# A change to a kernel

A Trainium2 kernel in raw Bass. Each change is traced through the code before it is run; then its result is given, and at the end why.

## The inputs

From the reference program:

~~~python
D_MODEL = 1024
BATCH = 1
SEQ = 512
DEPTH = 1
DEC_BATCH = 1
DEC_SEQ = 32
PAST_LEN = 512
CHUNK = 64
Q_BLOCK = 128
EPS = 1e-6
NEG = -1e30
H_A = 8
DK_A = 64
DV_A = 2 * DK_A
H_B = 8
DK_B = 64
DV_B = 64
N_BUCKETS = 32
MAX_DIST = 128
N_BRANCH = 2
N_KEYS = 128
N_EXPERTS = N_KEYS * N_KEYS
PEER_HEADS = 8
PEER_TOPK = 16
D_QUERY = 256
PEER_BLOCK = 256
QA_W = H_A * 2 * DK_A
KA_W = H_A * 2 * DK_A
VA_W = H_A * DV_A
QB_W = H_B * DK_B
KB_W = H_B * DK_B
VB_W = H_B * DV_B
F_W = H_B
G_W = N_BRANCH * D_MODEL
PROJ_WIDTH = QA_W + KA_W + VA_W + QB_W + KB_W + VB_W + F_W + G_W
kernel_name = "diff_fox_peer_streaming_encoder_step"
_drawn_inputs = setup_inputs
def setup_inputs(seed: int = 0) -> dict:
    key = jax.random.key(seed)
    ks = jax.random.split(key, 26)
    f32 = jnp.float32
    def nrm(k, shape, scale):
        return jax.random.normal(k, shape, f32) * scale
    return {
        "x_prompt": nrm(ks[0], (BATCH, SEQ, D_MODEL), 1.0),
        "x_sample": nrm(ks[1], (DEC_BATCH, DEC_SEQ, D_MODEL), 1.0),
        "cache_a_k": nrm(ks[2], (DEPTH, DEC_BATCH, PAST_LEN, H_A, 2, DK_A), 1.0),
        "cache_a_v": nrm(ks[3], (DEPTH, DEC_BATCH, PAST_LEN, H_A, DV_A), 1.0),
        "cache_b_k": nrm(ks[4], (DEPTH, DEC_BATCH, PAST_LEN, H_B, DK_B), 1.0),
        "cache_b_v": nrm(ks[5], (DEPTH, DEC_BATCH, PAST_LEN, H_B, DV_B), 1.0),
        "cache_b_logf": jax.nn.log_sigmoid(3.0 + nrm(ks[6], (DEPTH, DEC_BATCH, PAST_LEN, H_B), 0.5)),
        "rel_bias": nrm(ks[7], (N_BUCKETS, H_A), 0.5),
        "w_in": nrm(ks[8], (DEPTH, D_MODEL, PROJ_WIDTH), D_MODEL ** -0.5),
        "b_f": 3.0 + nrm(ks[9], (DEPTH, H_B), 0.5),
        "lam_q1": nrm(ks[10], (DEPTH, DK_A), 0.1),
        "lam_k1": nrm(ks[11], (DEPTH, DK_A), 0.1),
        "lam_q2": nrm(ks[12], (DEPTH, DK_A), 0.1),
        "lam_k2": nrm(ks[13], (DEPTH, DK_A), 0.1),
        "subln_g": 1.0 + nrm(ks[14], (DEPTH, DV_A), 0.05),
        "w_pa": nrm(ks[15], (DEPTH, VA_W, D_MODEL), VA_W ** -0.5),
        "w_pb": nrm(ks[16], (DEPTH, VB_W, D_MODEL), VB_W ** -0.5),
        "w_o": nrm(ks[17], (DEPTH, D_MODEL, D_MODEL), D_MODEL ** -0.5),
        "norm1_g": 1.0 + nrm(ks[18], (DEPTH, D_MODEL), 0.05),
        "norm2_g": 1.0 + nrm(ks[19], (DEPTH, D_MODEL), 0.05),
        "peer_wq": nrm(ks[20], (DEPTH, D_MODEL, PEER_HEADS * D_QUERY), D_MODEL ** -0.5),
        "peer_subkeys": nrm(ks[21], (DEPTH, PEER_HEADS, 2, N_KEYS, D_QUERY // 2), (D_QUERY // 2) ** -0.5),
        "peer_u": nrm(ks[22], (DEPTH, N_EXPERTS, D_MODEL), D_MODEL ** -0.5),
        "peer_v": nrm(ks[23], (DEPTH, N_EXPERTS, D_MODEL), PEER_HEADS ** -0.5),
        "final_g": 1.0 + nrm(ks[24], (D_MODEL,), 0.05),
    }
def setup_inputs(seed=0):
    import zlib
    import numpy as np
    out = dict(_drawn_inputs(seed))
    spreads = {}
    factors = {'cache_b_logf': 4.621, 'lam_q1': 6.36}
    for name, (base, spread) in spreads.items():
        noise = np.random.default_rng([zlib.crc32(name.encode()), seed]).standard_normal(out[name].shape)
        drawn = base * np.exp(spread * noise) if base else spread * noise
        out[name] = __import__('jax').numpy.asarray(drawn.astype(out[name].dtype))
    for name, factor in factors.items():
        out[name] = (out[name] * factor).astype(out[name].dtype)
    return out
~~~

## The kernel

This version passes the check below. Parts that the changes do not touch are left out, as marked.

~~~python
import math
from contextlib import ExitStack
import concourse.bass as bass
import numpy as np
from concourse import mybir
F32 = mybir.dt.float32
I32 = mybir.dt.int32
U32 = mybir.dt.uint32
ALU = mybir.AluOpType
ACT = mybir.ActivationFunctionType
AX = mybir.AxisListType
P = 128
D = 1024
# ... lines 14 to 19 left out
HEADS = 8
# ... lines 21 to 25 left out
CHUNK = 64
EPS = 1e-6
NEG = -1e30
LAMBDA_INIT = 0.8 - 0.6 * math.exp(-0.3 * 0)
TOPK = 16
SLOTS = HEADS * TOPK
N_KEYS = 128
PC = 16
CW = 256
WBUFS = 3
RING = 6
# ... lines 37 to 42 stand in the diff
REL = 384
QA, KA, VA, QB, KB, VB, FL, GL = 0, 1024, 2048, 3072, 3584, 4096, 4608, 4616
PROJ = [("f", FL, 0)]
PROJ += [("qa", QA + c, c // P) for c in range(0, 1024, CW)]
PROJ += [("qb", QB + c, c // P) for c in range(0, 512, CW)]
PROJ += [("g", GL + c, c // P) for c in range(0, 2048, CW)]
PROJ += [("ka", KA + c, c // P) for c in range(0, 1024, CW)]
PROJ += [("kb", KB + c, c // P) for c in range(0, 512, CW)]
PROJ += [("va", VA + c, c) for c in range(0, 1024, CW)]
PROJ += [("vb", VB + c, c) for c in range(0, 512, CW)]
CHUNKS = len(PROJ)
GROUPS = [(0,), (1, 2, 3, 4)]
LATER = 10
ZSTAGES = 4
FINISHED = 4
def rows_of(t):
    return P if t < TILES - 1 else DEC
def keys_of(t):
    return P * (t + 1) if t < TILES - 1 else NTOK
STEPS = [[v] for v in range(8)] + [[v, v + 1] for v in range(8, 16, 2)]
# ... lines 63 to 72 stand in the diff
    return (2 * v, 2 * v + 1) if v < 8 else (v + 8,)
def weight_items(event):
    what, i, p = event
    if what == "project":
        return [PROJ[p][:2]]
    if what != "front":
        return []
# ... lines 80 to 88 stand in the diff
    if what == "project":
        return 12.0
    if p == 0:
        return 12.0 if i == TILES - 1 else 4.0
    if ATTEND <= p < NORM_O:
# ... lines 94 to 104 stand in the diff
        part = []
        while n < len(todo) and (b == turns - 1 or done < total * (b + 1) / turns):
            part.append(todo[n])
            done += cost(todo[n])
            n += 1
        out.append(part)
    return out
def make_plan():
    plan = [("norm_h", 0, 0), ("turn_h", 0, 0), ("lambdas", 0, 0)]
    for i in range(HEADS):
        plan += [("project", 0, i), ("toeplitz", i, 0)]
# ... lines 116 to 130 left out
    for t in range(TILES - 1):
        ahead = [("project", 1, n) for n in range(early, CHUNKS)] if t == 0 else []
        ahead += [("front", t + 1, p) for p in range(PIECES)]
        parts = spread(ahead, weight_of, SLOTS // HALF - FINISHED)
        for b in range(SLOTS // HALF):
# ... lines 136 to 151 left out
UNITS, SAVES = {}, {}
# ... lines 153 to 158 left out
    UNITS[_g, CHUNKS], SAVES[_g, CHUNKS] = _n, _m
PLAN = make_plan()
WEIGHTS = [item for event in PLAN for item in weight_items(event)]
def landed_counts():
    count, out = [0] * WBUFS, []
    for n, (kind, _) in enumerate(WEIGHTS):
        count[n % WBUFS] += 32 if kind == "f" else 16
        out.append(count[n % WBUFS])
    return out
LANDED = landed_counts()
# ... lines 169 to 176 stand in the diff
ADDERS = adder_counts()
def v_adds(who, s):
    return max([count for name, count in ADDERS[:s] if name == who], default=0)
def bucket_table():
    half, exact = N_BUCKETS // 2, N_BUCKETS // 4
    rel = np.arange(REL) - 255
    n = np.abs(rel)
    nf = np.maximum(n, 1).astype(np.float32)
    large = exact + (np.log(nf / np.float32(exact)) / np.float32(math.log(MAX_DIST / exact))
                     * np.float32(half - exact)).astype(np.int32)
# ... lines 187 to 197 left out
class FrontArea:
    def __init__(self, M):
        self.oa = M[:, 0:1024]
        self.ob = M[:, 1024:1536]
        self.oaT = M[:, 1536:2560].rearrange("p (k q) -> p k q", k=8)
# ... lines 203 to 207 left out
        self.xres = M[:, 5120:6144]
        self.mT = M[:, 0:1024].rearrange("p (k q) -> p k q", k=8)
        self.ybg = M[:, 1024:1152]
        self.xbT = M[:, 1536:2560].rearrange("p (k q) -> p k q", k=8)
        self.pqT = M[:, 3072:5120].rearrange("p (k q) -> p k q", k=16)
        self.sc = M[:, 0:2048].rearrange("p (k q) -> p k q", k=PC)
        self.cand = M[:, 3072:5120].rearrange("p (h a b) -> p h a b", h=HEADS, a=TOPK)
        self.onehot = M[:, 0:2048].rearrange("p (s a) -> p s a", a=TOPK)
        self.top1 = M[:, 5120:5376].rearrange("p (k s) -> p k s", k=PC)
        self.ix1 = M[:, 5376:5632].bitcast(U32).rearrange("p (k s) -> p k s", k=PC)
        self.ixf = M[:, 5632:5888].rearrange("p (k s) -> p k s", k=PC)
# ... lines 219 to 224 left out
def build(nc, d):
    with ExitStack() as ctx:
        def sb(name, shape, dt=F32):
            return ctx.enter_context(nc.sbuf_tensor(name, shape, dt))
        def sem(name):
            return ctx.enter_context(nc.semaphore(name))
        def psum(name, n):
            return ctx.enter_context(nc.psum_tensor(name, [P, n], F32))
        ring_all = sb("ring", [P, RING * 2 * D])
        ring = ring_all[:, :].rearrange("p (r n) -> p r n", r=RING)
# ... lines 235 to 240 left out
        wbuf = sb("wbuf", [P, WBUFS, KT, CW])
        bias = sb("bias", [P, HEADS, 2 * P])
        x2 = sb("x2", [P, D])
# ... lines 244 to 246 left out
        ident = sb("ident", [P, P])
        causal = sb("causal", [P, P])
        sel32 = sb("sel32", [P, DEC])
        iota16 = sb("iota16", [P, TOPK])
        colg1 = sb("colg1", [P, KT])
        colsub = sb("colsub", [P, 1])
        lams = sb("lams", [P, 8])
        decay = sb("decay", [16, 12])
        bfcol = sb("bfcol", [16, 1])
        ckey = sb("ckey", [16, NTOK])
# ... lines 257 to 263 stand in the diff
        stage = sb("stage", [P, STAGES, BLOCK], I32)
        gw = sb("gw", [P, 2, SLOTS])
        dots = sb("dots", [P, RING])
        gel = sb("gel", [P, RING])
        diag = sb("diag", [P, DIAGS, P])
        nmax = sb("nmax", [P, 24])
        rsum = sb("rsum", [P, 24])
        rinv = sb("rinv", [P, 24])
        coef = sb("coef", [P, 8])
        sst = sb("sst", [P, 16])
# ... lines 274 to 285 left out
        ones_g, cscan_g = (vsum[0:16, i * most:(i + 1) * most] for i in range(2))
# ... lines 287 to 296 left out
        def fa(t):
            return front_t if t else front0
        ps_all = psum("ps", 1024)
        ps = [ps_all[:, 0:512], ps_all[:, 512:1024]]
# ... lines 301 to 306 left out
        w_used = sem("w_used")
# ... lines 308 to 340 left out
        maxed = sem("maxed")
        exped = sem("exped")
        merged_maps = sem("merged_maps")
        turned = sem("turned")
        turn_stored = sem("turn_stored")
        tail_stored = sem("tail_stored")
        pv_done = sem("pv_done")
        o_stored = sem("o_stored")
        oa_normed = sem("oa_normed")
        o_turned = sem("o_turned")
# ... lines 351 to 356 stand in the diff
        x2_stored = sem("x2_stored")
        xb_ready = sem("xb_ready")
        xb_turned = sem("xb_turned")
        xbT_stored = sem("xbT_stored")
        pq_mm = sem("pq_mm")
        pq_stored = sem("pq_stored")
        sc_mm = sem("sc_mm")
        sc_stored = sem("sc_stored")
        g_shift = sem("g_shift")
        g_exp = sem("g_exp")
        route_ready = sem("route_ready")
        packed = sem("packed")
        staged = [sem(f"staged{i}") for i in range(STAGES)]
        slot_free = sem("slot_free")
        row_landed = [sem(f"row_landed{r}") for r in range(RING)]
        seeded = sem("seeded")
        dotted = sem("dotted")
        gelued = sem("gelued")
        coef_set = sem("coef_set")
        v_added = sem("v_added")
        v_added_dve = sem("v_added_dve")
        coefd_set = sem("coefd_set")
# ... lines 379 to 391 left out
        def group_cols(g):
            return slice(P * GROUPS[g][0], P * GROUPS[g][0] + cols_of_group(g))
        def h_cols(t):
            c0 = P * (t - GROUPS[group_of(t)][0])
            return slice(c0, c0 + rows_of(t))
        def tile_cols(t):
            return slice(P * t, P * t + rows_of(t))
        def x_rows(t):
            return d["x_prompt"][0, P * t:P * t + P, :] if t < 4 else d["x_sample"][0, :, :]
        def score_bank(t, n):
            if t == TILES - 1:
                return (ps_all, pz_all)[n % 2]
            return (ps + pz)[n % score_banks(t)]
# ... lines 405 to 409 left out
        def slots_of(t):
            return SLOTS if t < 4 else SLOTS // 4
        @block.sync
        def _(sp):
# ... lines 414 to 423 left out
            matrices = {"pa": d["w_pa"], "pb": d["w_pb"], "o": d["w_o"], "wq": d["peer_wq"]}
            for n, (kind, col) in enumerate(WEIGHTS):
# ... lines 426 to 429 left out
                if n >= WBUFS:
                    sp.wait_ge(w_used, n - WBUFS + 1)
                wb, landed = wbuf[:, n % WBUFS], w_landed[n % WBUFS]
                if kind == "sk":
                    sp.dma_start(wb.rearrange("p a (b k) -> p (a b) k", b=2), d["subkT"].rearrange("s c k -> c s k")
# ... lines 435 to 437 left out
                if kind == "f":
                    with nc.allow_non_contiguous_dma(reason="eight columns of w_in"):
                        for r in range(2):
                            sp.dma_start(wb[:, :, 8 * r:8 * r + 8], src[:, :, col:col + 8]).then_inc(landed, 16)
                else:
                    sp.dma_start(wb[:, 0:src.shape[1], :], src[:, :, col:col + CW]).then_inc(landed, 16)
        @block.gpsimd
        def _(pool):
# ... lines 446 to 460 left out
            def gather(k, a, slot, waits):
                for who, value in waits:
                    pool.wait_ge(who, value)
                if waits:
                    pool.sem_inc(slot_free, 1)
                pool.indirect_dma_start(
                    out=ring[:, slot, :], out_offset=None, in_=d["uv"],
                    in_offset=bass.IndirectOffsetOnAxis(ap=stage[:, a, k:k + 1], axis=0),
                ).then_inc(row_landed[slot], 16)
            def experts(t, b, h):
                s0 = SLOTS * t + BLOCK * b
                q = s0 // BLOCK
                a = q % STAGES
# ... lines 474 to 477 left out
                if h == 0:
                    if q >= STAGES:
                        pool.wait_ge(dotted, s0 - BLOCK * (STAGES - 1))
                    nc.gpsimd.tensor_copy(stage[:, a, :], idx[:, t % 2, BLOCK * b:BLOCK * b + BLOCK]
                                          ).then_inc(staged[a], 1)
                    pool.wait_ge(staged[a], q // STAGES + 1)
                for k in range(HALF * h, HALF * h + HALF):
                    s = s0 + k
                    waits = []
                    if s >= RING:
                        who, count = ADDERS[s - RING]
                        waits = [(dotted, s - RING + 1), (adders[who], count)]
                    gather(k, a, s % RING, waits)
            def experts_loop(t):
                experts(t, 0, 0)
                experts(t, 0, 1)
                blocks = slots_of(t) // BLOCK
                with pool.Fori(0, (blocks - 2) // STAGES) as i:
                    for m in range(STAGES):
                        q = SLOTS * t // BLOCK + 1 + m
                        a = q % STAGES
                        pool.wait_ge(dotted, i * (BLOCK * STAGES) + BLOCK * (q - STAGES + 1))
                        pool.sem_inc(slot_free, 1)
                        nc.gpsimd.tensor_copy(stage[:, a, :], idx[:, t % 2, bass.ds(i * (BLOCK * STAGES) + BLOCK * (m + 1), BLOCK)]
                                              ).then_inc(staged[a], 1)
                        pool.wait_ge(staged[a], i + (q // STAGES + 1))
                        pool.sem_inc(slot_free, 1)
                        for k in range(BLOCK):
                            s = BLOCK * q + k
                            who, count = ADDERS[s - RING]
                            turn = (BLOCK - 1) * STAGES if who == "tensor" else STAGES
                            gather(k, a, s % RING, [(dotted, i * (BLOCK * STAGES) + (s - RING + 1)),
                                                    (adders[who], i * turn + count)])
# ... lines 511 to 518 left out
        def _(act):
# ... lines 520 to 554 left out
            def norm_h(t, _):
# ... lines 556 to 559 left out
                rms_sum(x2[0:r, :], xin[0:r, t % 2, :], r, t)
# ... lines 561 to 571 left out
            def project(g, i):
                n = cols_of_group(g)
                kind, col, f0 = PROJ[i]
                for m, unit in enumerate(units_of(g, i)):
# ... lines 576 to 585 left out
                    elif kind in ("va", "vb"):
                        dst = va if kind == "va" else vb
                        for j, t in enumerate(unit):
                            r = rows_of(t)
                            last = nc.scalar.activation(dst[0:r, t, f0:f0 + CW], bank[0:r, j * CW:(j + 1) * CW],
                                                        ACT.Copy)
                    else:
                        pair = bank[:, 0:len(unit) * n].rearrange("p (j n) -> p j n", j=len(unit))
                        f = slice(f0 + unit[0], f0 + unit[0] + len(unit))
# ... lines 595 to 597 left out
                        else:
                            b, turn = (SAVES[g, i] + m) % ZSTAGES, (SAVES[g, i] + m) // ZSTAGES
                            if turn:
                                act.wait_ge(z_saved[b], 16 * turn)
# ... lines 602 to 656 left out
            def turn_o(t, j):
# ... lines 658 to 663 left out
                else:
                    nc.scalar.activation(fa(t).oaT[:, 4 * j - 4:4 * j, 0:nq], src, ACT.Copy,
                                         scale=colsub[:, 0:1]).then_inc(oT_stored, 1)
            def front(t, p):
# ... lines 668 to 677 left out
                elif ATTEND <= p < NORM_O:
                    attend(t, p - ATTEND)
                elif p == NORM_O:
                    rms_root_(nq, 0, 8)
                    turn_o(t, 0)
                elif p == TURN_O:
                    act.wait_ge(oa_normed, t + 1)
                    act.dma_start(fa(t).gates[:, :, 0:nq], zT_t[:, 12:28, tile_cols(t)]).then_inc(gates_landed, 16)
                    act.dma_start(fa(t).xres[0:nq, :], x_rows(t)).then_inc(xres_landed, 16)
                    turn_o(t, 1)
                    turn_o(t, 2)
                elif p == NORM_X:
                    act.wait_ge(x2_stored, 4 * t + 4)
                    if t >= 2:
                        act.wait_ge(y_saved, 16 * (t - 1))
                    rms_sum(xb[0:nq, t % 2, :], x2[0:nq, :], nq, 0)
                    rms_root_(nq, 0, 1)
                elif p == TURN_X:
                    for half, bank in enumerate((pt, po)):
                        act.wait_ge(xb_turned, 2 * t + half + 1)
                        nc.scalar.activation(fa(t).xbT[:, 4 * half:4 * half + 4, 0:nq],
# ... lines 699 to 705 stand in the diff
                    for q in range(4):
                        act.wait_ge(sc_mm, 4 * t + q + 1)
                        nc.scalar.activation(fa(t).sc[0:nq, 4 * q:4 * q + 4, :],
                                             ps[q % 2][0:nq, 0:512].rearrange("p (k q) -> p k q", k=4), ACT.Copy
                                             ).then_inc(sc_stored, 1)
                elif p == PIECES - 1:
                    act.wait_ge(g_shift, t + 1)
                    nc.scalar.activation(fa(t).cand[0:nq, :, 1, :], fa(t).cand[0:nq, :, 0, :], ACT.Exp).then_inc(g_exp, 1)
            def pack_sample():
                t = TILES - 1
                act.wait_ge(route_ready, t + 1)
                for q in range(1, 4):
                    pp = slice(DEC * q, DEC * q + DEC)
                    cols = slice(DEC * q, DEC * q + DEC)
# ... lines 720 to 722 left out
            def gelu(slot, count):
                act.wait_ge(dotted, count)
                nc.scalar.activation(gel[:, slot:slot + 1], dots[:, slot:slot + 1], ACT.Gelu).then_inc(gelued, 1)
            def experts(t, b, h):
                s0 = SLOTS * t + BLOCK * b + HALF * h
                for s in range(s0, s0 + HALF):
                    gelu(s % RING, s + 1)
            def experts_loop(t):
                experts(t, 0, 0)
                experts(t, 0, 1)
                blocks = slots_of(t) // BLOCK
                with act.Fori(0, (blocks - 2) // STAGES) as i:
                    for m in range(BLOCK * STAGES):
                        s = SLOTS * t + BLOCK + m
                        gelu(s % RING, i * (BLOCK * STAGES) + (s + 1))
                experts(t, blocks - 1, 0)
                experts(t, blocks - 1, 1)
            def finish(t):
                nq = rows_of(t)
                act.wait_ge(summed, t + 1)
                act.wait_ge(dotted, SLOTS * t + slots_of(t))
# ... lines 744 to 766 left out
        def _(pe):
            item = [0]
            def next_w():
                n = item[0]
                pe.wait_ge(w_landed[n % WBUFS], LANDED[n])
                item[0] += 1
                return wbuf[:, n % WBUFS]
# ... lines 774 to 794 left out
            def project(g, i):
                n = cols_of_group(g)
                kind, col, f0 = PROJ[i]
                wb = next_w()
                if i == 0:
                    pe.wait_ge(h_stored, 8 * (GROUPS[g][-1] + 1))
                for m, unit in enumerate(units_of(g, i)):
# ... lines 802 to 805 left out
                    for j, x in enumerate(unit):
                        for k in range(KT):
                            if kind in ("va", "vb"):
                                r = rows_of(x)
                                out, left, right = bank[0:r, j * CW:(j + 1) * CW], hT[g][:, k, h_cols(x)], wb[:, k, :]
                            else:
                                w = 16 if kind == "f" else P
                                out, left, right = bank[0:w, j * n:(j + 1) * n], wb[:, k, x * P:x * P + w], hT[g][:, k, :]
# ... lines 814 to 816 left out
                pe.sem_inc(w_used, 1)
            def attend(t, step_):
                nq, nk = rows_of(t), keys_of(t)
                cols = slice(0, nq)
# ... lines 821 to 831 left out
                def scores(n):
# ... lines 833 to 836 left out
                    if n < 16:
                        h, m = n // 2, n % 2
                        half = slice(64 * m, 64 * m + 64)
                        q, kk = qaT[half, h, cols], kaT[half, h, :]
                    else:
                        h = n - 16
                        half = slice(64 * (h % 2), 64 * (h % 2) + 64)
# ... lines 844 to 868 left out
                def turn(u):
# ... lines 870 to 898 left out
                for i in range(max(len(before), len(now))):
                    if i < len(before):
                        turn(before[i])
# ... lines 902 to 913 left out
            def front(t, p):
                nq = rows_of(t)
                if ATTEND <= p < NORM_O:
                    attend(t, p - ATTEND)
                elif p == NORM_O:
                    pe.wait_ge(o_stored, 16 * t + 16)
                    turn_o(t, 0)
                elif p == TURN_O:
                    pe.wait_ge(oa_normed, t + 1)
                    turn_o(t, 1)
                    pe.wait_ge(oT_stored, 3 * t + 1)
                    turn_o(t, 2)
                elif YPROJ <= p < OPROJ:
                    c = p - YPROJ
# ... lines 928 to 960 stand in the diff
                        for k in range(4):
                            f = 4 * half + k
                            last = nc.tensor.transpose(bank[:, k * nq:(k + 1) * nq],
                                                       xb[0:nq, t % 2, f * P:(f + 1) * P], ident[0:nq, 0:nq])
                        last.then_inc(xb_turned, 1)
# ... lines 966 to 983 stand in the diff
                    for q in range(4):
                        if q >= 2:
                            pe.wait_ge(sc_stored, 4 * t + q - 1)
                        for k in range(4):
                            last = nc.tensor.matmul(ps[q % 2][0:nq, k * P:(k + 1) * P], fa(t).pqT[:, 4 * q + k, 0:nq],
                                                    subkT[:, 4 * q + k, :], start=True, stop=True)
                        last.then_inc(sc_mm, 1)
                    pe.wait_ge(sc_mm, 4 * t + 4)
                    pe.sem_inc(w_used, 1)
            def seed(t):
# ... lines 994 to 996 left out
                for c in range(2):
                    last = nc.tensor.matmul(acc[0:nq, c * 512:(c + 1) * 512], ident[0:nq, 0:nq],
                                            x2[0:nq, c * 512:(c + 1) * 512], start=True, stop=False,
                                            skip_group_check=True)
                last.then_inc(seeded, 1)
            def add_v(t, slot, parity, count):
                nq = rows_of(t)
                pe.wait_ge(coef_set, count)
                for c in range(2):
                    last = nc.tensor.matmul(acc[0:nq, c * 512:(c + 1) * 512], diag[:, parity, 0:nq],
                                            ring[:, slot, D + c * 512:D + (c + 1) * 512],
                                            start=False, stop=False, skip_group_check=True)
                last.then_inc(v_added, 1)
            def close(t):
                nq = rows_of(t)
                pick = ident if t < TILES - 1 else sel32
                pe.wait_ge(v_added_dve, v_adds("vector", SLOTS * t + slots_of(t)))
                for c in range(2):
                    last = nc.tensor.matmul(acc[0:nq, c * 512:(c + 1) * 512], pick[:, 0:nq],
                                            vsum[:, c * 512:(c + 1) * 512], start=False, stop=True,
                                            skip_group_check=True)
                last.then_inc(summed, 1)
            def experts(t, b, h):
                for k in range(HALF * h, HALF * h + HALF):
                    s = SLOTS * t + BLOCK * b + k
                    who, n = ADDERS[s]
                    if who == "tensor":
                        add_v(t, s % RING, (n - 1) % DIAGS, n)
                if b == slots_of(t) // BLOCK - 1 and h:
                    close(t)
            def experts_loop(t):
                experts(t, 0, 0)
                experts(t, 0, 1)
                blocks = slots_of(t) // BLOCK
                with pe.Fori(0, (blocks - 2) // STAGES) as i:
                    for m in range(STAGES):
                        for k in range(BLOCK - 1):
                            s = SLOTS * t + BLOCK * (m + 1) + k
                            n = ADDERS[s][1]
                            add_v(t, s % RING, (n - 1) % DIAGS, i * (STAGES * (BLOCK - 1)) + n)
# ... lines 1037 to 1054 left out
        def _(dve):
# ... lines 1056 to 1062 left out
            def rms_mean(n, a, b, width, from_act=True):
# ... lines 1064 to 1066 left out
                nc.vector.tensor_scalar(sst[0:n, a:b], sst[0:n, a:b], 1.0 / width, EPS, ALU.mult, ALU.add
                                        ).then_inc(ssq_mean, 1)
            def rms_invert(n, a, b):
# ... lines 1070 to 1073 left out
                step(nc.vector.tensor_tensor(t, r, r, ALU.mult))
                step(nc.vector.tensor_tensor(t, t, sst[0:n, a:b], ALU.mult))
                step(nc.vector.tensor_scalar(t, t, -0.5, 1.5, ALU.mult, ALU.add))
                step(nc.vector.tensor_tensor(r, r, t, ALU.mult))
# ... lines 1078 to 1081 left out
            def lambdas(_, __):
                dve.wait_ge(small_landed, 16 * 9)
                for j in range(2):
                    a = lamw[:, 2 * j * DKA:(2 * j + 1) * DKA]
                    nc.vector.tensor_tensor_reduce(out=a, in0=a, in1=lamw[:, (2 * j + 1) * DKA:(2 * j + 2) * DKA],
                                                   scale=1.0, scalar=0.0, op0=ALU.mult, op1=ALU.add,
# ... lines 1088 to 1090 left out
                step(nc.vector.tensor_scalar(lams[:, 5:6], lams[:, 4:5], -LAMBDA_INIT, None, ALU.add))
                step(nc.vector.tensor_scalar(colsub[:, :], colsub[:, :], 1.0 - LAMBDA_INIT, None, ALU.mult))
# ... lines 1093 to 1095 left out
            def decay_operands(n, src, k0, nq, q0, c0):
                step(nc.vector.tensor_scalar(ckey[:, k0:k0 + n], src, decay[:, 0:1], decay[:, 1:2],
                                             ALU.mult, ALU.add))
                step(nc.vector.tensor_scalar(cqry[:, c0:c0 + nq], src[:, q0:q0 + nq], decay[:, 2:3], decay[:, 3:4],
                                             ALU.mult, ALU.add))
            def norm_h(t, _):
                rms_mean(rows_of(t), t, t + 1, D)
            def turn_h(t, _):
                r = rows_of(t)
                rms_invert(r, t, t + 1)
                nc.vector.tensor_scalar(xin[0:r, t % 2, :], xin[0:r, t % 2, :], sstat[0:r, t:t + 1], None, ALU.mult
                                        ).then_inc(x_normed, 1)
            def project(g, i):
                if i == 1:
                    n = cols_of_group(g)
                    c0 = P * GROUPS[g][0]
                    prompt = min(n, SEQ - c0)
# ... lines 1113 to 1121 left out
                    step(nc.vector.tensor_tensor_scan(cscan_g[:, 0:prompt], ones_g[:, 0:prompt], flog_g[:, 0:prompt],
                                                      carry[:, 0:1] if g else 0.0, ALU.mult, ALU.add))
                    step(nc.vector.tensor_copy(carry[:, :], cscan_g[:, prompt - 1:prompt]))
                    decay_operands(prompt, cscan_g[:, 0:prompt], c0, prompt, 0, c0)
            def open_attention(t):
                nq = rows_of(t)
                if t == TILES - 1:
# ... lines 1129 to 1131 left out
                    step(nc.vector.tensor_tensor_scan(cscan, ones16, flog, 0.0, ALU.mult, ALU.add))
# ... lines 1133 to 1137 left out
                nc.vector.tensor_tensor(foxq[:, :, 0:nq], cq, pick, ALU.mult).then_inc(foxq_ready, 1)
            def attend(t, s):
# ... lines 1140 to 1142 left out
                for u in STEPS[s - 1] if 1 <= s <= len(STEPS) else ():
                    if u < 8:
                        dve.wait_ge(exped, 24 * t + 2 * u + 2)
                        step(nc.vector.reciprocal(rinv[0:nq, 2 * u:2 * u + 2], rsum[0:nq, 2 * u:2 * u + 2]))
                        step(nc.vector.tensor_scalar(coef[0:nq, u:u + 1], rinv[0:nq, 2 * u + 1:2 * u + 2],
                                                     rsum[0:nq, 2 * u:2 * u + 1], neglam[0:nq, :], ALU.mult, ALU.mult))
                        p0, p1 = fa(t).prob[0:nq, (2 * u) % 4, 0:nk], fa(t).prob[0:nq, (2 * u + 1) % 4, 0:nk]
                        nc.vector.scalar_tensor_tensor(p0, p1, coef[0:nq, u:u + 1], p0, ALU.mult, ALU.add
# ... lines 1151 to 1154 left out
                for i, u in enumerate(STEPS[s - 2] if s >= 2 else ()):
# ... lines 1156 to 1159 left out
                    nc.vector.tensor_scalar(dst, po[0:nq, DVB * i:DVB * i + dv], rinv[0:nq, r:r + 1],
                                            None, ALU.mult).then_inc(o_stored, 1)
# ... lines 1162 to 1164 left out
                        nc.vector.tensor_reduce(nmax[0:nq, n:n + 1], score_bank(t, n)[0:nq, 0:nk], AX.X, ALU.max,
                                                negate=True).then_inc(maxed, 1)
            def merge(t, c):
                nq = rows_of(t)
                if c == 0:
                    dve.wait_ge(gates_landed, 16 * (t + 1))
                for f in (2 * c, 2 * c + 1):
                    dve.wait_ge(y_mm, 8 * t + f + 1)
                    step(nc.vector.tensor_tensor(fa(t).mT[:, f, 0:nq], ps[f % 2][:, 0:nq], fa(t).gates[:, f, 0:nq], ALU.mult))
                    step(nc.vector.tensor_tensor(fa(t).ybg[:, 0:nq], ps[f % 2][:, P:P + nq], fa(t).gates[:, 8 + f, 0:nq],
                                                 ALU.mult))
# ... lines 1176 to 1188 stand in the diff
                step(last)
            def index8(vals, index, src, count, half):
                for j in range(count):
                    last = nc.vector.max_index(index(j)[:, 8 * half:8 * half + 8], vals(j)[:, 8 * half:8 * half + 8],
                                               src(j))
                step(last)
            def strike8(vals, src, count):
                for j in range(count):
                    last = nc.vector.match_replace(src(j), vals(j)[:, 0:8], src(j), -3.0e38)
                step(last)
            def top(t, i):
# ... lines 1200 to 1205 left out
                if i == 0:
                    dve.wait_ge(sc_stored, 4 * t + 4)
                    max8(v1, s1_, PC, 0)
                elif i == 1:
                    index8(v1, i1, s1_, PC, 0)
                elif i == 2:
                    strike8(v1, s1_, PC)
                elif i == 3:
                    max8(v1, s1_, PC, 1)
                elif i == 4:
                    index8(v1, i1, s1_, PC, 1)
                    step(nc.vector.tensor_copy(fa(t).ixf[0:nq], fa(t).ix1[0:nq]))
                elif i == 5:
# ... lines 1219 to 1221 left out
                    step(nc.vector.tensor_tensor(fa(t).cand[0:nq], s1, s2, ALU.add))
# ... lines 1223 to 1231 left out
                elif i in (8, 9):
# ... lines 1233 to 1239 left out
                    want = fa(t).pab[0:nq, b, :].rearrange("p (s o) -> p s o", o=1).broadcast_to([nq, SLOTS, TOPK])
                    here = iota16[0:nq, :].rearrange("p (o a) -> p o a", o=1).broadcast_to([nq, SLOTS, TOPK])
# ... lines 1242 to 1244 left out
                    step(nc.vector.tensor_tensor(oh, oh, keys, ALU.mult))
                    step(nc.vector.tensor_reduce(fa(t).e12[0:nq, b, :], fa(t).onehot[0:nq], AX.X, ALU.add))
                else:
                    step(nc.vector.scalar_tensor_tensor(fa(t).e12[0:nq, 0, :], fa(t).e12[0:nq, 0, :], float(N_KEYS),
                                                        fa(t).e12[0:nq, 1, :], ALU.mult, ALU.add))
# ... lines 1250 to 1252 left out
                    step(nc.vector.tensor_reduce(sst[0:nq, 0:8], gexp, AX.X, ALU.add))
                    step(nc.vector.reciprocal(sstat[0:nq, 0:8], sst[0:nq, 0:8]))
                    nc.vector.tensor_tensor(gw[0:nq, par, :].rearrange("p (h s) -> p h s", h=HEADS), gexp,
                                            sstat[0:nq, 0:8].rearrange("p (h o) -> p h o", o=1)
                                            .broadcast_to([nq, HEADS, TOPK]), ALU.mult).then_inc(route_ready, 1)
            def front(t, p):
                nq = rows_of(t)
                if ATTEND <= p < NORM_O:
                    attend(t, p - ATTEND)
                elif p == NORM_O:
                    dve.wait_ge(o_stored, 16 * t + 16)
                    step(nc.vector.tensor_tensor(fa(t).sq[0:nq, :], fa(t).oa[0:nq, :], fa(t).oa[0:nq, :], ALU.mult))
                    step(nc.vector.tensor_reduce(sst[0:nq, 0:8], fa(t).sq[0:nq, :].rearrange("p (h e) -> p h e", h=HEADS),
                                                 AX.X, ALU.add))
                    rms_mean(nq, 0, 8, DVA, from_act=False)
                elif p == TURN_O:
                    rms_invert(nq, 0, 8)
                    oa_h = fa(t).oa[0:nq, :].rearrange("p (h e) -> p h e", h=HEADS)
                    nc.vector.tensor_tensor(oa_h, oa_h, sstat[0:nq, 0:8].rearrange("p (h o) -> p h o", o=1)
                                            .broadcast_to([nq, HEADS, DVA]), ALU.mult).then_inc(oa_normed, 1)
                elif YPROJ < p <= OPROJ:
                    merge(t, p - YPROJ - 1)
# ... lines 1275 to 1281 stand in the diff
                    rms_invert(nq, 0, 1)
                    dve.wait_ge(x2_stored, 4 * t + 4)
                    dve.wait_ge(rows_landed, 32)
                    nc.vector.scalar_tensor_tensor(xb[0:nq, t % 2, :], x2[0:nq, :], sstat[0:nq, 0:1], g2row[0:nq, :],
                                                   ALU.mult, ALU.mult).then_inc(xb_ready, 1)
                elif p >= TOP:
                    top(t, p - TOP)
            def dot(t, slot, landed):
                dve.wait_ge(row_landed[slot], landed)
                u = ring[:, slot, 0:D]
                nc.vector.tensor_tensor_reduce(out=u, in0=u, in1=xb[:, t % 2, :], scale=1.0, scalar=0.0,
                                               op0=ALU.mult, op1=ALU.add, accum_out=dots[:, slot:slot + 1]
                                               ).then_inc(dotted, 1)
            def weigh(t, slot, parity, g, gelus, adds):
                nq = rows_of(t)
                if adds is not None:
                    dve.wait_ge(v_added, adds)
                dve.wait_ge(gelued, gelus)
# ... lines 1300 to 1315 stand in the diff
                    return count if more is None else more * per_turn + count
                def weight(k):
                    if more is None:
                        return gw[:, t % 2, j + k:j + k + 1]
                    return gw[:, t % 2, bass.ds(more * (BLOCK * STAGES) + (j + k), 1)]
                for k in range(HALF * h, HALF * h + HALF):
                    s = BLOCK * q + k
                    dot(t, s % RING, at(16 * (s // RING + 1), 16 * (BLOCK * STAGES // RING)))
                for k in range(HALF * h, HALF * h + HALF):
                    s = BLOCK * q + k
                    who, n = ADDERS[s]
                    if who == "tensor":
# ... lines 1328 to 1335 stand in the diff
                    if t == TILES - 1:
                        dve.wait_ge(packed, 16 * 9)
                    if t:
                        dve.wait_ge(summed, t)
                half_block(t, SLOTS * t // BLOCK + b, h, BLOCK * b, None, b == 0)
            def experts_loop(t):
                experts(t, 0, 0)
                experts(t, 0, 1)
                blocks = slots_of(t) // BLOCK
                with dve.Fori(0, (blocks - 2) // STAGES) as i:
                    for m in range(STAGES):
                        for h in range(2):
                            half_block(t, SLOTS * t // BLOCK + 1 + m, h, BLOCK * (m + 1), i, False)
                experts(t, blocks - 1, 0)
                experts(t, blocks - 1, 1)
            def finish(t):
# ... lines 1352 to 1355 left out
                nc.vector.scalar_tensor_tensor(xb[0:nq, t % 2, :], acc[0:nq, :], sstat[0:nq, 8:9], gfrow[0:nq, :],
                                               ALU.mult, ALU.mult).then_inc(y_ready, 1)
# ... lines 1358 to 1369 left out
def kernel(**inputs):
# ... lines 1371 to 1377 left out
    a["subkT"] = np.ascontiguousarray(np.asarray(inputs["peer_subkeys"])[0].reshape(PC, N_KEYS, P).transpose(0, 2, 1))
# ... lines 1379 to 1391 left out
    p, s = slice(0, SEQ), slice(SEQ, NTOK)
# ... lines 1393 to 1399 left out
~~~

## The check

Each version is built for the chip and then run in the instruction-level simulator with its race detector on. The run must end, and the outputs must be finite and agree with the reference within bounds. A version can fail by a data race, a semaphore race, a deadlock, NaN or inf, wrong values, a read of memory that it has not written, or a refusal by the build. The simulator fills memory that was never written with NaN and refuses most reads of bytes that still belong to an earlier tile.

## Change 1, to the kernel above

~~~diff
--- before.py
+++ after.py
@@ -37,6 +37,7 @@
 BLOCK = 4
 HALF = BLOCK // 2
 DIAGS = 9
+EARLY = 11
 LATE = (19, 30)
 STAGES = 3
 QK_SCALE = DKA ** -0.5
@@ -63,10 +64,10 @@
 ATTEND, NORM_O, TURN_O = 1, 1 + len(STEPS) + 2, 2 + len(STEPS) + 2
 YPROJ = TURN_O + 1
 OPROJ = YPROJ + 4
-NORM_X = OPROJ + 2
+NORM_X = OPROJ + 4
 TURN_X = NORM_X + 1
 QPROJ = TURN_X + 1
-SCORE = QPROJ + 4
+SCORE = QPROJ + 8
 TOP = SCORE + 1
 PIECES = TOP + 11
 def score_tasks(v):
@@ -80,9 +81,9 @@
     if YPROJ <= p < OPROJ:
         return [("pa", CW * (p - YPROJ)), ("pb", CW * (p - YPROJ))]
     if OPROJ <= p < NORM_X:
-        return [("o", CW * (2 * (p - OPROJ) + j)) for j in range(2)]
+        return [("o", CW * (p - OPROJ))]
     if QPROJ <= p < SCORE:
-        return [("wq", CW * (2 * (p - QPROJ) + j)) for j in range(2)]
+        return [("wq", CW * (p - QPROJ))]
     return [("sk", 0)] if p == SCORE else []
 def weight_of(event):
     what, i, p = event
@@ -94,11 +95,13 @@
         return 5.0
     if p >= TOP:
         return 6.0
+    if OPROJ <= p < NORM_X or QPROJ <= p < SCORE:
+        return 1.8
     return 4.0 if p in (NORM_O, TURN_O, NORM_X, TURN_X) else 3.5
 def wait_of(p):
     if ATTEND <= p < NORM_O or p >= TOP:
-        return 5.0
-    return 3.0 if p in (NORM_O, TURN_O, NORM_X, TURN_X) else 0.5
+        return 5.0 if p < TOP else 4.0
+    return 3.0 if p in (NORM_O, TURN_O, NORM_X, TURN_X) else 1.0
 def spread(todo, cost, turns):
     total, done, n, out = sum(map(cost, todo)), 0.0, 0, []
     for b in range(turns):
@@ -169,8 +172,10 @@
 def adder_counts():
     counts, out = {"tensor": 0, "vector": 0}, []
     for s in range(SLOTS * (TILES - 1) + SLOTS // 4):
+        who_early = "vector" if s < BLOCK * EARLY and s % BLOCK else None
         late = s < SLOTS * (TILES - 1) and LATE[0] <= s % SLOTS // BLOCK < LATE[1]
         who = "vector" if s % BLOCK == BLOCK - 1 and not late else "tensor"
+        who = who_early or who
         counts[who] += 1
         out.append((who, counts[who]))
     return out
@@ -257,7 +262,7 @@
         cqry = sb("cqry", [16, NTOK])
         carry = sb("carry", [16, 1])
         vsum = sb("vsum", [P, D])
-        coefd = sb("coefd", [P, 1])
+        coefd = sb("coefd", [P, STAGES])
         lfs = sb("lfs", [16, DEC])
         foxq = x2[0:16, :].rearrange("p (h q) -> p h q", h=HEADS)
         idx = sb("idx", [P, 2, SLOTS], I32)
@@ -351,6 +356,7 @@
         oT_stored = sem("oT_stored")
         gates_landed = sem("gates_landed")
         xres_landed = sem("xres_landed")
+        ya_mm = sem("ya_mm")
         y_mm = sem("y_mm")
         m_stored = sem("m_stored")
         o_mm = sem("o_mm")
@@ -699,7 +705,7 @@
                                              bank[:, 0:4 * nq].rearrange("p (k q) -> p k q", k=4), ACT.Copy
                                              ).then_inc(xbT_stored, 1)
                 elif QPROJ <= p < SCORE:
-                    for f in range(4 * (p - QPROJ), 4 * (p - QPROJ) + 4):
+                    for f in (2 * (p - QPROJ), 2 * (p - QPROJ) + 1):
                         act.wait_ge(pq_mm, PC * t + f + 1)
                         nc.scalar.activation(fa(t).pqT[:, f, 0:nq], ps[f % 2][:, 0:nq], ACT.Copy).then_inc(pq_stored, 1)
                 elif p == SCORE:
@@ -928,33 +934,38 @@
                     if c == 0:
                         pe.wait_ge(oT_stored, 3 * t + 3)
                     wa = next_w()
-                    wb = next_w()
                     for j in range(2):
                         f = 2 * c + j
                         if f >= 2:
                             pe.wait_ge(m_stored, 8 * t + f - 1)
                         for k in range(8):
-                            nc.tensor.matmul(ps[f % 2][:, 0:nq], wa[:, k, j * P:(j + 1) * P], fa(t).oaT[:, k, 0:nq],
-                                             start=(k == 0), stop=(k == 7))
+                            last = nc.tensor.matmul(ps[f % 2][:, 0:nq], wa[:, k, j * P:(j + 1) * P],
+                                                    fa(t).oaT[:, k, 0:nq], start=(k == 0), stop=(k == 7))
+                    last.then_inc(ya_mm, 1)
+                    pe.wait_ge(ya_mm, 4 * t + c + 1)
+                    pe.sem_inc(w_used, 1)
+                    wb = next_w()
+                    for j in range(2):
+                        f = 2 * c + j
                         for k in range(4):
                             last = nc.tensor.matmul(ps[f % 2][:, P:P + nq], wb[:, k, j * P:(j + 1) * P],
                                                     fa(t).obT[:, k, 0:nq], start=(k == 0), stop=(k == 3))
                         last.then_inc(y_mm, 1)
                     pe.wait_ge(y_mm, 8 * t + 2 * c + 2)
-                    pe.sem_inc(w_used, 2)
+                    pe.sem_inc(w_used, 1)
                 elif OPROJ <= p < NORM_X:
                     if p == OPROJ:
                         pe.wait_ge(m_stored, 8 * t + 8)
-                    for c in (2 * (p - OPROJ), 2 * (p - OPROJ) + 1):
-                        w = next_w()
-                        if c >= 2:
-                            pe.wait_ge(x2_stored, 4 * t + c - 1)
-                        for k in range(8):
-                            last = nc.tensor.matmul(ps[c % 2][0:nq, 0:CW], fa(t).mT[:, k, 0:nq], w[:, k, :],
-                                                    start=(k == 0), stop=(k == 7))
-                        last.then_inc(o_mm, 1)
-                        pe.wait_ge(o_mm, 4 * t + c + 1)
-                        pe.sem_inc(w_used, 1)
+                    c = p - OPROJ
+                    w = next_w()
+                    if c >= 2:
+                        pe.wait_ge(x2_stored, 4 * t + c - 1)
+                    for k in range(8):
+                        last = nc.tensor.matmul(ps[c % 2][0:nq, 0:CW], fa(t).mT[:, k, 0:nq], w[:, k, :],
+                                                start=(k == 0), stop=(k == 7))
+                    last.then_inc(o_mm, 1)
+                    pe.wait_ge(o_mm, 4 * t + c + 1)
+                    pe.sem_inc(w_used, 1)
                 elif p == TURN_X:
                     pe.wait_ge(xb_ready, t + 1)
                     for half, bank in enumerate((pt, po)):
@@ -966,18 +977,18 @@
                 elif QPROJ <= p < SCORE:
                     if p == QPROJ:
                         pe.wait_ge(xbT_stored, 2 * t + 2)
-                    for c in (2 * (p - QPROJ), 2 * (p - QPROJ) + 1):
-                        w = next_w()
-                        for j in range(2):
-                            f = 2 * c + j
-                            if f >= 2:
-                                pe.wait_ge(pq_stored, PC * t + f - 1)
-                            for k in range(8):
-                                last = nc.tensor.matmul(ps[f % 2][:, 0:nq], w[:, k, j * P:(j + 1) * P],
-                                                        fa(t).xbT[:, k, 0:nq], start=(k == 0), stop=(k == 7))
-                            last.then_inc(pq_mm, 1)
-                        pe.wait_ge(pq_mm, PC * t + 2 * c + 2)
-                        pe.sem_inc(w_used, 1)
+                    c = p - QPROJ
+                    w = next_w()
+                    for j in range(2):
+                        f = 2 * c + j
+                        if f >= 2:
+                            pe.wait_ge(pq_stored, PC * t + f - 1)
+                        for k in range(8):
+                            last = nc.tensor.matmul(ps[f % 2][:, 0:nq], w[:, k, j * P:(j + 1) * P],
+                                                    fa(t).xbT[:, k, 0:nq], start=(k == 0), stop=(k == 7))
+                        last.then_inc(pq_mm, 1)
+                    pe.wait_ge(pq_mm, PC * t + 2 * c + 2)
+                    pe.sem_inc(w_used, 1)
                 elif p == SCORE:
                     subkT = next_w().rearrange("p a (b k) -> p (a b) k", b=2)
                     pe.wait_ge(pq_stored, PC * t + PC)
@@ -1176,13 +1187,12 @@
                     nc.vector.tensor_tensor(fa(t).mT[:, f, 0:nq], fa(t).mT[:, f, 0:nq], fa(t).ybg[:, 0:nq], ALU.add
                                             ).then_inc(m_stored, 1)
                     dve.wait_ge(m_stored, 8 * t + f + 1)
-            def add_x(t, c0):
+            def add_x(t, c):
                 nq = rows_of(t)
-                for c in (c0, c0 + 1):
-                    dve.wait_ge(o_mm, 4 * t + c + 1)
-                    cc = slice(c * CW, (c + 1) * CW)
-                    nc.vector.tensor_tensor(x2[0:nq, cc], ps[c % 2][0:nq, 0:CW], fa(t).xres[0:nq, cc], ALU.add
-                                            ).then_inc(x2_stored, 1)
+                dve.wait_ge(o_mm, 4 * t + c + 1)
+                cc = slice(c * CW, (c + 1) * CW)
+                nc.vector.tensor_tensor(x2[0:nq, cc], ps[c % 2][0:nq, 0:CW], fa(t).xres[0:nq, cc], ALU.add
+                                        ).then_inc(x2_stored, 1)
             def max8(vals, src, count, half):
                 for j in range(count):
                     last = nc.vector.max(vals(j)[:, 8 * half:8 * half + 8], src(j))
@@ -1275,7 +1285,7 @@
                 elif OPROJ < p <= NORM_X:
                     if p == OPROJ + 1:
                         dve.wait_ge(xres_landed, 16 * (t + 1))
-                    add_x(t, 2 * (p - OPROJ - 1))
+                    add_x(t, p - OPROJ - 1)
                     if p == NORM_X:
                         rms_mean(nq, 0, 1, D)
                 elif p == TURN_X:
@@ -1300,16 +1310,17 @@
                 pick = ident if t < TILES - 1 else sel32
                 nc.vector.tensor_scalar(diag[:, parity, 0:nq], pick[:, 0:nq], gel[:, slot:slot + 1], g,
                                         ALU.mult, ALU.mult).then_inc(coef_set, 1)
-            def add_v(slot, g, gelus, coefs, adds):
+            def add_v(slot, turn, g, gelus, coefs, adds):
                 dve.wait_ge(gelued, gelus)
-                nc.vector.tensor_scalar(coefd[:, :], gel[:, slot:slot + 1], g, None, ALU.mult).then_inc(coefd_set, 1)
+                c = coefd[:, turn:turn + 1]
+                nc.vector.tensor_scalar(c, gel[:, slot:slot + 1], g, None, ALU.mult).then_inc(coefd_set, 1)
                 dve.wait_ge(coefd_set, coefs)
                 v = ring[:, slot, D:2 * D]
                 if adds is None:
-                    last = nc.vector.tensor_scalar(vsum[:, :], v, coefd[:, 0:1], None, ALU.mult)
+                    last = nc.vector.tensor_scalar(vsum[:, :], v, c, None, ALU.mult)
                 else:
                     dve.wait_ge(v_added_dve, adds)
-                    last = nc.vector.scalar_tensor_tensor(vsum[:, :], v, coefd[:, 0:1], vsum[:, :], ALU.mult, ALU.add)
+                    last = nc.vector.scalar_tensor_tensor(vsum[:, :], v, c, vsum[:, :], ALU.mult, ALU.add)
                 last.then_inc(v_added_dve, 1)
             def half_block(t, q, h, j, more, first):
                 def at(count, per_turn):
@@ -1328,8 +1339,8 @@
                         weigh(t, s % RING, (n - 1) % DIAGS, weight(k), at(s + 1, BLOCK * STAGES),
                               at(n - DIAGS, (BLOCK - 1) * STAGES) if n > DIAGS else None)
                     else:
-                        add_v(s % RING, weight(k), at(s + 1, BLOCK * STAGES), at(n, STAGES),
-                              None if first else at(n - 1, STAGES))
+                        add_v(s % RING, n % STAGES, weight(k), at(s + 1, BLOCK * STAGES), at(n, STAGES),
+                              None if first and n == v_adds("vector", SLOTS * t) + 1 else at(n - 1, STAGES))
             def experts(t, b, h):
                 if b == 0 and h == 0:
                     dve.wait_ge(route_ready, t + 1)
~~~

### Trace

1. Hunks in order.
 - `EARLY = 11` is a new constant.
 - `NORM_X = OPROJ + 4` and `SCORE = QPROJ + 8` add pieces, so PIECES grows by 6.
 - `weight_items` gives one `o` or `wq` item per piece instead of two.
 - `weight_of` and `wait_of` get new costs, which move pieces in PLAN.
 - `adder_counts` makes slots with `s % 4 != 0` and `s < 44` go to "vector".
 - `coefd` grows from [P,1] to [P,3].
 - Semaphore `ya_mm` is added.
 - ACT's QPROJ handles two f values per piece.
 - PE's YPROJ runs both `pa` products, releases that buffer, then both `pb` products. OPROJ and QPROJ take one chunk each.
 - DVE's `add_x` takes one c; `add_v` takes a `turn` column; the `None` condition for the first vsum write is narrower.

2. Weight order. Items come from PLAN in order: YPROJ gives pa, pb; OPROJ+c gives `("o", 256c)`, c = 0..3; QPROJ+c gives `("wq", 256c)`, c = 0..7, ending at column 2048. PE calls `next_w()` twice per YPROJ piece, once per OPROJ piece and once per QPROJ piece. Items and calls match, so `LANDED[n]` stays aligned.

3. Early release of the `pa` buffer. Could SP refill it while matmuls still read it? `last` is the k=7 matmul of j=1, and `last.then_inc(ya_mm, 1)` is followed by `pe.wait_ge(ya_mm, 4 * t + c + 1)` before `pe.sem_inc(w_used, 1)`. For t=0: values 1, 2, 3, 4; t=4, c=3: 20. Four increments occur per tile, all from PE. The Trainium skill's TensorE page says MATMULs start and complete in program order, so j=0's are done too. The `pb` release waits `y_mm` 8t+2c+2, and the two increments sum to the former 2.

4. PSUM in YPROJ. Order is now pa into `ps[0]`, pa into `ps[1]`, pb into `ps[0]` columns P.., pb into `ps[1]`. Does pb's `start=True` damage pa's sums? The Trainium skill's PSUM page says `first_mm` clears bits over the bank, not data; pa's group in that bank is finished by then, so its data stays. DVE reads `ps[0]` only after `y_mm` 8t+f+1, which pb j=0 raises; PE is then on `ps[1]`. The next piece writes f=2 into `ps[0]` only after `m_stored` 8t+1, and f=3 into `ps[1]` after 8t+2. The pb writes follow those same waits. No bank is shared at once.

5. Can YPROJ now block? PE's piece c=1 waits `m_stored` 8t+1 and 8t+2 from DVE's `merge(t, 0)` at the same piece, which needs `y_mm` 8t+1 and 8t+2 from PE's previous piece. The chain runs backwards in PLAN only. SP needs `w_used` at n-2, which is now met sooner. Closed.

6. OPROJ. PE c = 0..3 at OPROJ..OPROJ+3. DVE: `OPROJ < p <= NORM_X` with `add_x(t, p - OPROJ - 1)` gives c = 0..3, the last at NORM_X. PE c=2 writes `ps[0]` after `x2_stored` 4t+1, from DVE at piece OPROJ+1, earlier than OPROJ+2. c=3 waits 4t+2 from DVE at OPROJ+2. At p=OPROJ DVE still runs `merge(t, 3)`, which PE's `m_stored` 8t+8 wait needs. `xres_landed` is still waited on at OPROJ+1. ACT's NORM_X wait `x2_stored` 4t+4 is met by DVE's `add_x` in that piece, issued before `rms_mean`. Closed.

7. QPROJ. c = 0..7 gives f = 0..15 on PE; ACT's `(2 * (p - QPROJ), 2 * (p - QPROJ) + 1)` covers the same. PE f=2 waits `pq_stored` 16t+1, from ACT in piece QPROJ; last f=15 waits 16t+14. SCORE still waits `PC * t + PC`. No DVE branch matches these pieces: `p >= TOP` starts at SCORE+1. Closed.

8. Adder table. For s = 0..7: T1, V1, V2, V3, T2, V4, V5, V6. At s=40..43: T11, V31..V33. From 44 the old pattern returns; LATE starts at block 19, beyond 11. Pool's gather of s=7 waits `dotted` 2 and the vector count 1, both from s=1. DVE's half-block for s=0,1 does both dots, then `weigh` and `add_v`, needing gathers 0 and 1 only. No circular wait with RING=6. PE's `experts` skips vector slots, and `close` waits `v_adds("vector", ...)` from the same table.

9. Do loops with a fixed stride meet the uneven pattern? `make_plan`'s choice of loop tile lies partly in omitted lines, but tiles `range(TILES - 1)` are planned half-block by half-block there. For t=4 the first loop block has s=516, and s-6=510 belongs to tile 3, block 31, outside LATE. Each trip of 12 slots has 9 tensor and 3 vector adds, so `i * turn + count` holds, as do `(n-1) % 9` and `n % 3`. The two trips ((8-2)/3) fit.

10. `coefd` reuse. Add n writes column n%3, last read by add n-3. Add n-1 waited `v_added_dve` at n-2, so n-3 is finished. For a tile's first add n there is no accumulate wait: add n+1 overwrites the column of n-2, and add n-1 waited for n-2. Add n+2 overwrites that of n-1, and add n+1 waited for n. The new value is read after `dve.wait_ge(coefd_set, coefs)` with coefs = n, so the DVE read-after-write the Trainium skill warns of is covered. Operand `c` is a [P,1] fp32 scalar in the same quadrant; legal.

11. First vsum write. Block 0 of tile 0 has V1, V2, V3 with `first` true. `v_adds("vector", 0)` is 0, so only n=1 passes None; n=2 waits 1, n=3 waits 2. Without the new condition V2 and V3 would have overwritten. For t≥1 slot k=3 of block 0 has n = previous total + 1. The overwrite follows `dve.wait_ge(summed, t)`.

12. vsum is also `ones_g, cscan_g`, used by `project(g, 1)`. Now V1 writes vsum in the first half of block 0 rather than in the second. Could `project(1, 1)` come later? It is deferred only if `early` ≤ 1. The line defining `early` is left out; `LATER = 10` of 27 chunks suggests chunk 1 lies ahead of the deferred part. In the printed text nothing puts it after V1. This is the open point.

13. `gel` reuse: gelu s+6 waits `dotted` s+7; DVE reads gel s in `add_v`, waits `coefd_set`, then issues later dots. Closed for the new vector slots. Ring `v` is overwritten only after `adders[who]`; closed.

14. Moving pieces: all engines use one PLAN, `spread` keeps order and the last turn takes the remainder, so none is lost. Space grows 8 bytes per partition; one semaphore more.

15. Weighing: counts, buffers and banks all agree. The riskiest new access is the vsum accumulation three times per block, closed by `dve.wait_ge(v_added_dve, adds)` and the narrowed None. Residual risk is the vsum alias in step 12. The forecast is a pass.

Verdict before the run: it passes the check (chance of passing: 86 in 100).

### Result

The version passed the check.

## Why change 1 passed

A near version failed with a data race:

~~~text
RaceCondition: Single-core race (core 0)
WRITE(coefd) without proper synchronization with prior op READ(coefd) which is DVE instruction #327, but this WRITE is only synchronized with DVE instructions through #326.
[cut]
~~~

From that version to this one:

~~~diff
--- before.py
+++ after.py
@@ -263,5 +263,5 @@
         carry = sb("carry", [16, 1])
         vsum = sb("vsum", [P, D])
-        coefd = sb("coefd", [P, 1])
+        coefd = sb("coefd", [P, STAGES])
         lfs = sb("lfs", [16, DEC])
         foxq = x2[0:16, :].rearrange("p (h q) -> p h q", h=HEADS)
@@ -1311,14 +1311,15 @@
                 nc.vector.tensor_scalar(diag[:, parity, 0:nq], pick[:, 0:nq], gel[:, slot:slot + 1], g,
                                         ALU.mult, ALU.mult).then_inc(coef_set, 1)
-            def add_v(slot, g, gelus, coefs, adds):
+            def add_v(slot, turn, g, gelus, coefs, adds):
                 dve.wait_ge(gelued, gelus)
-                nc.vector.tensor_scalar(coefd[:, :], gel[:, slot:slot + 1], g, None, ALU.mult).then_inc(coefd_set, 1)
+                c = coefd[:, turn:turn + 1]
+                nc.vector.tensor_scalar(c, gel[:, slot:slot + 1], g, None, ALU.mult).then_inc(coefd_set, 1)
                 dve.wait_ge(coefd_set, coefs)
                 v = ring[:, slot, D:2 * D]
                 if adds is None:
-                    last = nc.vector.tensor_scalar(vsum[:, :], v, coefd[:, 0:1], None, ALU.mult)
+                    last = nc.vector.tensor_scalar(vsum[:, :], v, c, None, ALU.mult)
                 else:
                     dve.wait_ge(v_added_dve, adds)
-                    last = nc.vector.scalar_tensor_tensor(vsum[:, :], v, coefd[:, 0:1], vsum[:, :], ALU.mult, ALU.add)
+                    last = nc.vector.scalar_tensor_tensor(vsum[:, :], v, c, vsum[:, :], ALU.mult, ALU.add)
                 last.then_inc(v_added_dve, 1)
             def half_block(t, q, h, j, more, first):
@@ -1339,5 +1340,5 @@
                               at(n - DIAGS, (BLOCK - 1) * STAGES) if n > DIAGS else None)
                     else:
-                        add_v(s % RING, weight(k), at(s + 1, BLOCK * STAGES), at(n, STAGES),
+                        add_v(s % RING, n % STAGES, weight(k), at(s + 1, BLOCK * STAGES), at(n, STAGES),
                               None if first and n == v_adds("vector", SLOTS * t) + 1 else at(n - 1, STAGES))
             def experts(t, b, h):
~~~

The change breaks most easily on `coefd`. `add_v` writes it with one DVE `tensor_scalar` and reads it in the next DVE instruction. Before the change a block had at most one vector add. Before the next one came the dots of a later half-block, whose `dotted` ACT awaits before raising `gelued`. So `dve.wait_ge(gelued, gelus)` also ordered the new write after the old read.

With `EARLY`, slots k=2 and k=3 of one half-block are both vector adds. Both dots are issued before either add, so k=3's `gelued` says nothing about k=2's read. k=2's own `dve.wait_ge(coefd_set, coefs)` covers only its write. That matches the message: synchronized through #326 (likely k=2's write), but not with the read #327. The likely pair is such a k=2 read and k=3 write; the message gives no slots.

`c = coefd[:, turn:turn + 1]` with `n % STAGES` repairs this. Add n overwrites the column last read by add n-3, and add n-1 has already waited for `v_added_dve` n-2. Where add n-1 is a tile's first, it skips that wait, but add n-2 had already waited for n-3. The rule, that an overwrite needs synchronization with the earlier read even on DVE, comes from the message. The Trainium skill's VectorE page warns of same-engine read-after-write.

The trace in hindsight. The forecast was right. Step 10 decided it: column n%3, last read by add n-3, covered by add n-1's wait for n-2. The near version's race confirms that this reuse was the real hazard. Step 15 ranks the vsum accumulation as riskiest, while the near run failed on `coefd`, which step 10 had already closed.

Step 12 rested on the left-out line that sets `early`, and step 9 partly on left-out plan lines. The pass shows no reported conflict over the `vsum` alias and loop counts that agree in the checked run; it settles nothing about a chip.

To carry over. When a change puts several uses of one small scratch operand into a half-block that held one, check whether any wait before each overwrite covers the previous read, since a wait on the earlier write or on dots issued before it does not.
